# A change to a kernel

A Trainium2 kernel in raw Bass. Each change is traced through the code before it is run; then its result is given, and at the end why.

## The inputs

From the reference program:

~~~python
D_MODEL = 1024
BATCH = 1
SEQ = 512
DEPTH = 1
GRID_W = 64
HEAD_DIM = 64
NA_HEADS = 8
NA_WIN_H = 8
NA_WIN_W = 16
GQA_HEADS = 8
GQA_KV_HEADS = 2
Q_BLOCK = 128
ROPE_THETA = 10000.0
PEER_HEADS = 8
PEER_NKEYS = 128
PEER_EXPERTS = PEER_NKEYS * PEER_NKEYS
PEER_QDIM = 256
PEER_HALF = PEER_QDIM // 2
PEER_TOPK = 16
PEER_CHUNK = 128
EPS = 1e-6
NA_WIDTH = NA_HEADS * HEAD_DIM
GQA_Q_WIDTH = GQA_HEADS * HEAD_DIM
GQA_KV_WIDTH = GQA_KV_HEADS * HEAD_DIM
IN_SPLITS = (NA_WIDTH, NA_WIDTH, NA_WIDTH, GQA_Q_WIDTH, GQA_KV_WIDTH, GQA_KV_WIDTH, D_MODEL, D_MODEL)
IN_WIDTH = sum(IN_SPLITS)
IN_SPLIT_POINTS = tuple(int(p) for p in np.cumsum(IN_SPLITS)[:-1])
PLE_DIM = 256
D_MIX_SSD = D_MODEL
D_MIX_CONV = D_MODEL
D_MIX = D_MIX_SSD + D_MIX_CONV
SSD_HEAD_DIM = 64
SSD_HEADS = D_MIX_SSD // SSD_HEAD_DIM
SSD_GROUPS = 2
HEADS_PER_GROUP = SSD_HEADS // SSD_GROUPS
D_STATE = 64
SSD_CONV_W = 4
CHUNK = 128
SSD_CONV_DIM = D_MIX_SSD + 2 * SSD_GROUPS * D_STATE
SC_CONV_W = 3
def setup_inputs(seed=0):
    out = dict(first_inputs(seed))
    for name, value in second_inputs(seed + 1).items():
        if name != "x":
            out[name + "_2"] = value
    return out
def setup_inputs(seed=0):
    import zlib
    import numpy as np
    out = dict(_drawn_inputs(seed))
    spreads = {}
    factors = {'gqa_q_norm_g': 3.447, 'gqa_k_norm_g': 3.252, 'ssd_conv_b_2': 3.496, 'd_skip_2': 2.843}
    for name, (base, spread) in spreads.items():
        noise = np.random.default_rng([zlib.crc32(name.encode()), seed]).standard_normal(out[name].shape)
        drawn = base * np.exp(spread * noise) if base else spread * noise
        out[name] = jnp.asarray(drawn.astype(out[name].dtype))
    for name, factor in factors.items():
        out[name] = (out[name] * factor).astype(out[name].dtype)
    return out
~~~

## The kernel

This version passes the check below. Parts that the changes do not touch are left out, as marked.

~~~python
from contextlib import ExitStack
import numpy as np
import concourse.bass as bass
from concourse import mybir
F32 = mybir.dt.float32
F32R = mybir.dt.float32r
U32 = mybir.dt.uint32
BF16 = mybir.dt.bfloat16
ALU = mybir.AluOpType
ACT = mybir.ActivationFunctionType
AX = mybir.AxisListType.X
P = 128
SEQ = 512
TT = SEQ // P
D = 1024
KT = D // P
EPS = 1e-6
GRID_W = 64
DH = 64
HEADS = 8
# ... lines 21 to 23 left out
KEYS = 2 * P
KEY0 = (0, P // 2, P + P // 2, SEQ - KEYS)
ROPE_THETA = 10000.0
PK = 128
# ... lines 28 to 30 left out
SLOTS = PH * TOPK
GT = TT - 1
DT = TT - 1
DN = DT * P
RG = 5
# ... lines 36 to 41 left out
Q_TOK = 32
Q_BLK = P // Q_TOK
# ... lines 44 to 48 left out
SG = 2
# ... lines 50 to 53 left out
PLE = 256
NEG = -1.0e30
LOWEST = -3.4028235e38
WBLK = 4096
RING = 3
B_QB, B_KVB, B_VA, B_KA, B_QA = range(5)
# ... lines 60 to 67 stand in the diff
RAW = 4
ZC = 256
I_XBC = 0
I_DT = XBC_TILES // 2
# ... lines 72 to 77 stand in the diff
C_SW = C_CB + XBC_TILES
NCOL = C_SW + KT * SC_W
# ... lines 80 to 95 left out
class Core:
    def __init__(self, nc, ctx, t):
        self.nc, self.t = nc, t
        sb = lambda name, shape, dt=F32: ctx.enter_context(nc.sbuf_tensor(name, shape, dt))
        self.X = sb("x_res", [P, TT, D])
        self.XT = sb("XT", [P, KT, SEQ])
        self.tab = sb("tab_sb", [P, NTAB])
        self.cols = sb("cols_sb", [P, NCOL])
        self.rows = sb("rows_sb", [P, NROW])
        self.ss = sb("ss", [P, TT])
        self.ms = sb("ms", [P, TT])
        self.rn = sb("rn", [P, TT])
        self.half = sb("half", [P, 48])
        self.bank = [ctx.enter_context(nc.psum_tensor(f"bank{i}", [P, 512], F32)) for i in range(8)]
        self.w_loaded = [ctx.enter_context(nc.semaphore(f"w_loaded{i}")) for i in range(RING)]
        self.ur = sb("ur", [P, 2, KT * P])
        self.ar = sb("ar", [P, 2, SEQ])
        self.squared, self.meaned, self.rooted, self.scaled, self.turned, self.out_a, self.out_d = signals(
            nc, ctx, "squared meaned rooted scaled turned out_a out_d")
        self.row_in = signals(nc, ctx, "row_in0 row_in1 row_in2 row_in3")
        self.const_in, self.step = signals(nc, ctx, "const_in step")
        self.steps = 0
        self.xhi, self.xlo, self.whi, self.wlo, self.stored = signals(nc, ctx, "x_hi x_lo w_hi w_lo o_stored")
        self.ident = self.tab[:, T_ID:T_ID + P]
        self.tri = self.tab[:, T_TRI:T_TRI + P]
        self.iota = self.tab[:, T_IOTA:T_IOTA + P]
    def ring(self, ctx, name):
        self.W = ctx.enter_context(self.nc.sbuf_tensor(name, [P, RING, WBLK], F32))
    def w(self, b, n, cols=P):
        return self.W[:, b % RING, 0:n].rearrange("p (k c) -> p k c", c=cols)
    def load_w(self, sp, b):
        sp.dma_start(self.W[:, b % RING, :], self.t["w_stream"][b]).then_inc(self.w_loaded[b % RING], 16)
# ... lines 128 to 131 left out
    def wait_w(self, pe, b):
        pe.wait_ge(self.w_loaded[b % RING], 16 * (b // RING + 1))
def signals(nc, ctx, names):
    return [ctx.enter_context(nc.semaphore(n)) for n in names.split()]
N_FIRST, N_EXPERTS, N_FINAL, N_PRE, N_POST = range(5)
def norm_sums(act, c, src, junk, made=None, at=0):
    for tt in range(TT):
        if made is not None:
            act.wait_ge(made, at + tt + 1)
        act.activation(junk[:, tt], src[:, tt], ACT.Square, accum_out=c.ss[:, tt:tt + 1]).then_inc(c.squared, 1)
def norm_rsqrt(pool, c, n):
    pool.wait_ge(c.squared, (n + 1) * TT)
# ... lines 144 to 161 stand in the diff
        if kt >= 4 and n in HALVES:
            pe.wait_ge(c.xlo, HALVES[n] + kt - 3)
        elif kt >= 4:
            pe.wait_ge(c.out_d if kt % 2 else c.out_a, OUT[n] + kt // 2 - 1)
        for tt in range(TT):
            mm = pe.transpose(c.bank[kt % 4][:, tt * P:(tt + 1) * P], src[:, tt, kt * P:(kt + 1) * P], c.ident)
        mm.then_inc(c.turned, 1)
# ... lines 169 to 192 stand in the diff
        HN = a.y
        Xh, Xl = c.Xh, c.Xl
        Wh = [ctx.enter_context(nc.sbuf_tensor(f"Ih{i}", [P, IN_PIECE], F32R)) for i in range(3)]
        Wl = [ctx.enter_context(nc.sbuf_tensor(f"Il{i}", [P, IN_PIECE], F32R)) for i in range(3)]
# ... lines 197 to 200 left out
        KR = a.y[:, :, 0:P]
        (grp, grp_a, grp_d, set0, hsum, hroot, roped, rturn, rout, rout_d, va_kept, pieced) = signals(
            nc, ctx, "grp grp_a grp_d set0 hsum hroot roped rturn rout rout_d va_kept pieced")
# ... lines 204 to 210 left out
        def piece(i):
            b, part = IN_PIECES[i]
# ... lines 213 to 215 left out
        def project_out(g, copy, sem):
            src = bank(g)
# ... lines 218 to 246 left out
        def _(act):
            copy = lambda o, i, s: act.activation(o, i, ACT.Copy, scale=s)
            def hi(i):
                c.wait_w(act, IN_PIECES[i][0])
                if i - 3 in ends:
                    act.wait_ge(grp, 4 * (ends[i - 3] + 1))
                elif i >= 3:
                    act.wait_ge(pieced, i - 2 - IN_PIECES[i - 3][0])
                act.activation(Wh[i % 3][:], piece(i), ACT.Copy).then_inc(c.whi, 1)
# ... lines 256 to 294 left out
        def _(dve):
            def lo(i):
                dve.wait_ge(c.whi, i + 1)
                dve.tensor_tensor(Wl[i % 3][:], piece(i), Wh[i % 3][:].bitcast(F32), ALU.subtract).then_inc(c.wlo, 1)
# ... lines 299 to 336 left out
            for tt in range(TT):
# ... lines 338 to 341 left out
                for f in range(2):
                    s_f = sin[:, :, f].unsqueeze(1).broadcast_to([P, HR, 2, DH // 4])
                    last = dve.tensor_tensor(halves(S2[:, tt])[:, :, :, f], halves(QK[:, tt])[:, :, :, 1 - f], s_f, ALU.mult)
# ... lines 345 to 347 left out
            for tt in range(TT):
# ... lines 349 to 353 left out
                last = dve.tensor_tensor(KR[:, tt], S1[:, tt, ATT_W:], S2[:, tt, ATT_W:], ALU.add)
# ... lines 355 to 425 left out
        mx = ctx.enter_context(nc.sbuf_tensor("mx", [P, UNITS], F32))
# ... lines 427 to 429 left out
        scored, maxed, negated, expd, turned, pt_a, pt_d, weighed, inverted, y_out, v_placed = signals(
            nc, ctx, "scored maxed negated expd turned2 pt_a pt_d weighed inverted y_out v_place")
# ... lines 432 to 537 left out
        sb = lambda name, shape, dt=F32: ctx.enter_context(nc.sbuf_tensor(name, shape, dt))
        yT, mT = sb("yT", [P, KT, SEQ]), sb("mT", [P, KT, SEQ])
        sg = c.ur[:].rearrange("p r (j t) -> p r j t", j=2)
        Xh, Xl = c.Xh, c.Xl
        PIECE = KT * P
        Wh = [sb(f"Ph{i}", [P, PIECE], F32R) for i in range(2)]
        Wl = [sb(f"Pl{i}", [P, PIECE], F32R) for i in range(2)]
        (grp, gated, halfd, merged, xg, added) = signals(
            nc, ctx, "m_grp gated halved merged x_grp x_added")
# ... lines 547 to 551 left out
        junk = mT[:].rearrange("p a b -> p (a b)").rearrange("p (t d) -> p t d", t=TT)
# ... lines 553 to 555 left out
        def hi(act, i):
            b, src = piece(i)
            c.wait_w(act, b)
            if 2 <= i < GP + 2:
                act.wait_ge(grp, 4 * ((i - 2) // 2) + i % 2 + 1)
            elif i >= GP + 2:
                nh, part = divmod(i - 2 - GP, OP)
                act.wait_ge(xg, nh * OG + (OG if part == OP - 1 else part + 1))
            act.activation(Wh[i % 2][:], src, ACT.Copy).then_inc(c.whi, 1)
        def lo(dve, i):
            dve.wait_ge(c.whi, W_MERGE + i + 1)
            dve.tensor_tensor(Wl[i % 2][:], piece(i)[1], Wh[i % 2][:].bitcast(F32), ALU.subtract).then_inc(c.wlo, 1)
# ... lines 568 to 688 left out
    def __init__(self, c, ctx):
        self.c = c
        i0, i1, i2, self.hied, self.loed, self.done, self.gelud, k0, k1, t0, t1 = signals(
            c.nc, ctx, "u_in0 u_in1 u_in2 u_hi u_lo u_done u_gelud ue_kept0 ue_kept1 ue_tabled0 ue_tabled1")
        self.u_in, self.kept, self.tabled = (i0, i1, i2), (k0, k1), (t0, t1)
        third = c.XT[:, 0:2].rearrange("p a b -> p (a b)")
        self.raw = [x.rearrange("p (k e) -> p k e", e=P) for x in (c.ur[:, 0], c.ur[:, 1], third)]
# ... lines 696 to 710 left out
    def hi(self, act, n, end=PK):
        if n < end:
            act.wait_ge(self.u_in[n % 3], 16 * (n // 3 + 1))
            if n >= 2:
                act.wait_ge(self.done, n - 1)
            act.activation(self.Uh[n % 2][:], self.raw[n % 3], ACT.Copy).then_inc(self.hied, 1)
    def lo(self, dve, n):
        if n < PK:
            dve.wait_ge(self.hied, n + 1)
            dve.tensor_tensor(self.Ul[n % 2][:], self.raw[n % 3], self.Uh[n % 2][:].bitcast(F32), ALU.subtract).then_inc(self.loed, 1)
    def products(self, pe, n, bank, part=0, parts=1):
# ... lines 722 to 726 left out
        h, l, ps = self.Uh[r], self.Ul[r], c.bank[bank + r][:, 0:DN]
# ... lines 728 to 741 left out
    def __init__(self, c, ctx):
        sb = lambda name, shape, dt=F32: ctx.enter_context(c.nc.sbuf_tensor(name, shape, dt))
        self.c = c
        self.x = sb("gx", [P, D])
        self.idx = sb("gidx", [P, SLOTS], U32)
        self.gate = sb("ggate", [P, SLOTS])
        self.hid = sb("ghid", [P, SLOTS])
        self.rows, self.ready, self.gelud, self.gated, self.used = signals(c.nc, ctx, "ga_rows ga_ready ga_gelud ga_gated ga_used")
        self.landed = signals(c.nc, ctx, " ".join(f"ga_in{i}" for i in range(RG)))
    def buffers(self, *rows):
        self.ring = rows
# ... lines 753 to 756 left out
        at = bass.IndirectOffsetOnAxis(ap=self.idx[:, s % SLOTS:s % SLOTS + 1], axis=0)
# ... lines 758 to 772 left out
        sb = lambda name, shape, dt=F32: ctx.enter_context(nc.sbuf_tensor(name, shape, dt))
        Xh, Xl = c.Xh, c.Xl
        Wh = [sb(f"Qh{i}", [P, KT, P], F32R) for i in range(2)]
        Wl = [sb(f"Ql{i}", [P, KT, P], F32R) for i in range(2)]
# ... lines 777 to 821 left out
            def hi(g):
                if g < NQ:
                    c.wait_w(act, B_PQ + g // 4)
                    if g >= 2:
                        act.wait_ge(qg, g - 1)
                    act.activation(Wh[g % 2][:], piece(g), ACT.Copy).then_inc(c.whi, 1)
# ... lines 828 to 838 left out
            def lo(g):
                if g < NQ:
                    dve.wait_ge(c.whi, W_QUERY + g + 1)
                    dve.tensor_tensor(Wl[g % 2][:], piece(g), Wh[g % 2][:].bitcast(F32), ALU.subtract).then_inc(c.wlo, 1)
# ... lines 843 to 866 left out
        first = ctx.enter_context(nc.sbuf_tensor("stage", [P, PK * Q_TOK], F32))
# ... lines 868 to 870 left out
        flat = c.W[:].rearrange("p a b -> p (a b)")
        at = [0]
# ... lines 873 to 893 left out
        part = S2.bitcast(U32).rearrange("p (n s) -> p n s", s=SLOTS)
# ... lines 895 to 1192 left out
def phase_experts(c, early, gat):
# ... lines 1194 to 1202 left out
    with ExitStack() as ctx:
        sb = lambda name, shape, dt=F32: ctx.enter_context(nc.sbuf_tensor(name, shape, dt))
        early.buffers(ctx, "Un")
        A = [sb(f"A{i}", [P, DN]) for i in range(RA)]
        ring = sb("ring", [P, RG, D])
# ... lines 1208 to 1272 left out
        def _(pe):
# ... lines 1274 to 1277 left out
            for p in range(PK):
# ... lines 1279 to 1283 left out
                for tt in range(DT):
                    tok = slice(tt * P, (tt + 1) * P)
                    for nh in range(2):
                        cut, ps = slice(nh * 512, (nh + 1) * 512), out_bank(tt, nh)[:]
# ... lines 1288 to 1331 left out
        def _(dve):
# ... lines 1333 to 1387 left out
            for tt in range(DT):
                for nh in range(2):
# ... lines 1390 to 1408 stand in the diff
        @block.sync
        def _(sp):
            sp.dma_start(nf[:], t["norm_f"]).then_inc(c.const_in, 16)
# ... lines 1412 to 1439 left out
        def _(pe):
            transposes_pe(pe, c, HN, T_PRE)
# ... lines 1442 to 1448 stand in the diff
        self.dt = sb("dt", [P, TT, SH])
        self.adt = sb("adt", [P, TT, SH])
        self.mx = self.xbcT[:, 0:KT].rearrange("p a b -> p (a b)").rearrange("p (t d) -> p t d", t=TT)
def phase_mixer_in(c, m_, raw, Xh, Xl):
# ... lines 1453 to 1460 stand in the diff
        cs = c.ur[:, 1].rearrange("p (r t) -> p r t", r=2)
# ... lines 1462 to 1467 stand in the diff
        NX, NZ = XBC_TILES, D // ZC * TT
        G_DT, G_Z, G_SC = NX, NX + 1, NX + 1 + NZ
        def done(b):
# ... lines 1471 to 1473 left out
                return G_Z + TT * (b - I_DT)
# ... lines 1475 to 1481 stand in the diff
        def _(pool):
# ... lines 1483 to 1485 left out
        def _(pe):
# ... lines 1487 to 1495 left out
            def w(b, stride, at, n):
                return lambda k: tuple(x[b % 2][:, k * stride + at:k * stride + at + n] for x in (Wh, Wl))
# ... lines 1498 to 1513 left out
            for m in range(KT):
# ... lines 1515 to 1520 left out
                for j in range(4):
                    b = I_SC + 2 * m + j // 2
                    pe.wait_ge(c.wlo, W_PRE + b + 1)
                    group(c.bank[4 * (m % 2) + j][:], w(b, P, j % 2 * KT * P, P), x_all).then_inc(grp, 1)
# ... lines 1525 to 1535 stand in the diff
            hi(0)
# ... lines 1537 to 1559 left out
            for m in range(KT):
# ... lines 1561 to 1563 left out
                if m >= 2:
                    act.wait_ge(vdone, m - 1)
                act.activation(cs[:, m % 2], bk[0][:], ACT.Copy).then_inc(c_out, 1)
# ... lines 1567 to 1579 stand in the diff
                    lo(n // 2 + 1)
# ... lines 1581 to 1618 left out
                lo(b)
# ... lines 1620 to 1630 stand in the diff
                lo(I_SC + 2 * m + 2)
                dve.wait_ge(grp, G_SC + 4 * m + 3)
# ... lines 1633 to 1639 stand in the diff
    with ExitStack() as ctx:
        sb = lambda name, shape: ctx.enter_context(nc.sbuf_tensor(name, shape, F32))
# ... lines 1642 to 1651 left out
        cbm = sb("cbm", [P, 2, P])
# ... lines 1653 to 1682 stand in the diff
                    cut = slice(g * GW, (g + 1) * GW)
                    pool.tensor_tensor(heads(y[:, cc, cut]), heads(m_.xs[:, cc, cut]), bc(c.rows[:, R_DSK + g * HG:R_DSK + (g + 1) * HG], SP_),
                                       ALU.mult).then_inc(ydsk, 1)
# ... lines 1686 to 1694 left out
            for v in range(UN):
                cc, g = divmod(v, SG)
                yo = y[:, cc, g * GW:(g + 1) * GW]
# ... lines 1698 to 1706 left out
        def _(pe):
# ... lines 1708 to 1722 left out
            def decays(v):
                cc, g = divmod(v, SG)
                rows, tok = slice(64 * g, 64 * g + 64), slice(cc * P, (cc + 1) * P)
# ... lines 1726 to 1731 left out
                    mm = pe.matmul(c.bank[h // 4][:, (h % 4) * P:(h % 4 + 1) * P], a1, c.tri, start=True, stop=True)
# ... lines 1733 to 1744 stand in the diff
                cc, g = divmod(v, SG)
                rows, tok = slice(64 * g, 64 * g + 64), slice(cc * P, (cc + 1) * P)
# ... lines 1747 to 1760 left out
                if cc + 1 < TT:
                    pe.matmul(c.bank[5][rows, :], bt[:, cc, rows], xdd[:, cc % 2, g * GW:(g + 1) * GW], start=True, stop=True).then_inc(stg, 1)
            for kt in range(KT):
# ... lines 1764 to 1775 stand in the diff
            act.activation(dst[:], dst[:], ACT.Exp).then_inc(e2, 1)
            for cc in range(TT):
                act.wait_ge(turned, cc + 1)
                act.activation(m_.xs[:, cc, 0:512], c.bank[0][:], ACT.Copy).then_inc(x_out, 1)
                act.activation(bt[:, cc], c.bank[2][:, 0:P], ACT.Copy).then_inc(x_out, 1)
            for i in range(UN + 2):
# ... lines 1782 to 1784 left out
                v = i - 2
# ... lines 1786 to 1806 stand in the diff
            dve.wait_ge(e2, 1)
            for g in range(SG):
# ... lines 1809 to 1821 left out
            for v in range(UN):
# ... lines 1823 to 1828 stand in the diff
                dve.wait_ge(ydsk, v + 1)
                if cc >= 1:
                    dve.wait_ge(offd, 2 * (cc - 1) + g + 1)
                    link(dve.tensor_tensor(heads(tmp[:]), heads(c.bank[4][:]), bc(eacs[:, cc, g * HG:(g + 1) * HG], SP_), ALU.mult))
# ... lines 1833 to 1838 stand in the diff
                        dve.tensor_copy(st[:], c.bank[5][:]).then_inc(stv, 1)
                    else:
                        st3 = st[:].rearrange("p (h w) -> p h w", w=SP_)
                        dve.wait_ge(offd, 2 * cc)
# ... lines 1843 to 1848 stand in the diff
                cc, g = divmod(v, SG)
                cut = slice(g * GW, (g + 1) * GW)
                last = dve.scalar_tensor_tensor(out=y[:, cc, cut], in0=y[:, cc, cut], scalar=sgn[:, 2, v:v + 1], in1=nrm[:, cut],
# ... lines 1852 to 1879 stand in the diff
                sp.wait_ge(xo, g + 1)
                sp.dma_start(out[:, tt, nh * 512:(nh + 1) * 512], c.X[:, tt, nh * 512:(nh + 1) * 512]).then_inc(c.stored, 16)
# ... lines 1882 to 1899 stand in the diff
                    mm = pe.matmul(c.bank[4 + g % 4][:], pT[:, k, tt * P:(tt + 1) * P], ple[:, k, nh * 512:(nh + 1) * 512],
                                   start=k == 0, stop=k == PLE // P - 1)
                mm.then_inc(pg, 1)
# ... lines 1903 to 1927 stand in the diff
# ... lines 1928 to 1930 left out
        def _(pool):
# ... lines 1932 to 1938 stand in the diff
                dve.tensor_tensor(mx, c.bank[g][:], mx, ALU.add).then_inc(out0, 1)
            dve.wait_ge(c.rooted, N_POST + 1)
            dve.wait_ge(c.const_in, CONST_POST)
            for tt in range(TT):
# ... lines 1943 to 1953 stand in the diff
# ... lines 1954 to 1957 left out
class Attention:
    def __init__(self, c, ctx):
        self.y = ctx.enter_context(c.nc.sbuf_tensor("y", [P, TT, 2 * ATT_W], F32))
    def inputs(self, c, ctx):
        sb = lambda name, shape: ctx.enter_context(c.nc.sbuf_tensor(name, shape, F32))
# ... lines 1963 to 1969 left out
def build(nc, t, upto=99):
    with ExitStack() as ctx:
        c = Core(nc, ctx, t)
        with ExitStack() as tmp:
            c.Xh, c.Xl = (tmp.enter_context(nc.sbuf_tensor(n, [P, KT, SEQ], F32R)) for n in ("XH", "XL"))
# ... lines 1975 to 1995 left out
# ... lines 1996 to 2011 stand in the diff
# ... lines 2012 to 2017 left out
def _rows(w, cols, k=None):
    w = w[:, cols]
    return w.reshape(w.shape[0] // P, P, w.shape[1]).transpose(1, 0, 2)
def _tables():
# ... lines 2022 to 2027 left out
    tok = np.arange(SEQ)
# ... lines 2029 to 2038 left out
def _bias(rpb):
    rows = SEQ // GRID_W
    col, row = np.arange(SEQ) // rows, np.arange(SEQ) % rows
# ... lines 2042 to 2044 left out
        at, keys = np.arange(q * P, (q + 1) * P), np.arange(KEY0[q], KEY0[q] + KEYS)
# ... lines 2046 to 2050 left out
def pack(x, norm1_g, w_in, na_rpb, gqa_q_norm_g, gqa_k_norm_g, w_proj_a, w_proj_b, w_out, norm2_g,
         peer_w_q, peer_sub_keys, peer_u, peer_v, norm_f_g, p_2, norm_pre_2, norm_post_2, w_in_2,
         ssd_conv_w_2, ssd_conv_b_2, dt_bias_2, a_log_2, d_skip_2, ssd_norm_2, sc_conv_w_2, w_out_2,
# ... lines 2054 to 2060 stand in the diff
            n = w.shape[1] * w.shape[2]
            to[b, :, at:at + n] = w.reshape(P, n)
            at += n
    put_in = lambda b, *parts: put(b, *parts, to=blocks_in)
    cut = lambda a, n: slice(a, a + n)
# ... lines 2066 to 2068 left out
    for m in range(KT):
# ... lines 2070 to 2072 left out
        for i, js in enumerate(((2, 0), (1, 3))):
            put_in(I_SC + 2 * m + i, *[_rows(w2, cut(s0 + D * j + P * m, P)) for j in js])
# ... lines 2075 to 2082 stand in the diff
        put_in(I_XBC + b, _rows(w2, cut(2 * P * b, 2 * P)))
# ... lines 2084 to 2087 left out
    col = lambda v: v.reshape(-1, P).T
    cols = np.zeros((P, NCOL), np.float32)
    for at, v in ((C_G1, norm1_g[0]), (C_G2, norm2_g[0]), (C_GPRE, norm_pre_2[0]), (C_CB, ssd_conv_b_2[0])):
# ... lines 2091 to 2122 left out
~~~

## The check

Each version is built for the chip and then run in the instruction-level simulator with its race detector on. The run must end, and the outputs must be finite and agree with the reference within bounds. A version can fail by a data race, a semaphore race, a deadlock, NaN or inf, wrong values, a read of memory that it has not written, or a refusal by the build. The simulator fills memory that was never written with NaN and refuses most reads of bytes that still belong to an earlier tile. The race detector takes semaphore waits and drains, with what follows from them, as order. Queue order serves between TensorE's matmuls and transposes, except in the row-tile case below; on another engine it does not order a compute instruction's write after an earlier compute instruction's read, whatever the distance. It also counts as data races, when nothing orders them, two engines on one PSUM bank and 32-partition quadrant, reads included; two matmuls from different row tiles of one tiling mode into one bank and quadrant; and two Pool instructions in which different Q7 cores both read or both write the same 16 partitions, the cores being counted from each operand's start partition. A wait on an engine's compute instruction covers its earlier compute instructions. Most reads of SBUF or PSUM bytes last written under another tensor's name are refused, padding included.

## Change 1, to the kernel above

~~~diff
--- before.py
+++ after.py
@@ -60,8 +60,9 @@
 B_MERGE = 5
 B_OUT = B_MERGE + KT
 B_PQ = B_OUT + 2
-B_MIX = B_PQ + 4
-B_PLE = B_MIX + 4
+B_CONV = B_PQ + 4
+B_SSD = B_CONV + 1
+B_PLE = B_SSD + 2
 B_GATE = B_PLE + 1
 NB = B_GATE + 2
 WIN = 2048
@@ -72,6 +73,8 @@
 I_Z = I_DT + 1
 I_SC = I_Z + D // ZC
 NI = I_SC + 2 * KT
+PARTS = 4
+PART = WBLK // PARTS
 C_G1, C_G2, C_GPRE = 0, KT, 2 * KT
 C_CW = 3 * KT
 C_CB = C_CW + XBC_TILES * CONV_W
@@ -144,18 +147,21 @@
     pool.tensor_scalar(c.ms[:], c.ss[:], 1.0 / D, EPS, ALU.mult, ALU.add).then_inc(c.meaned, 1)
     pool.wait_ge(c.meaned, n + 1)
     pool.tensor_tensor(c.rn[:], c.ms[:], c.half[:, 0:TT], ALU.pow).then_inc(c.rooted, 1)
-S_PROJECT, S_MERGED, S_EXPERTS, S_PRE = (KT * i for i in range(4))
+S_PROJECT, S_MERGED, S_EXPERTS, S_PRE, S_CONV, S_SCAN, S_POST = (KT * i for i in range(7))
 IN_PIECE = 512
 IN_PIECES = [(b, part) for b in range(5) for part in range(4 if b == B_KVB else 8)]
 W_MERGE = len(IN_PIECES)
 W_QUERY = W_MERGE + 2 * KT + 2 * 4
 W_PRE = W_QUERY + 2 * PH
+W_CONV = W_PRE + NI + 2
+W_SSD, W_GATE = W_CONV + PARTS, W_CONV + 3 * PARTS
 T_FIRST, T_MERGE, T_EXPERTS, T_PRE, T_SCAN, T_POST = range(6)
-OUT = {T_MERGE: 0, T_SCAN: KT // 2, T_POST: KT}
-HALVES = {T_FIRST: S_PROJECT, T_EXPERTS: S_EXPERTS, T_PRE: S_PRE}
+OUT = {T_MERGE: 0}
+HALVES = {T_FIRST: S_PROJECT, T_EXPERTS: S_EXPERTS, T_PRE: S_PRE, T_SCAN: S_SCAN, T_POST: S_POST}
 SCALED = {T_FIRST: TT, T_EXPERTS: 2 * TT, T_PRE: 3 * TT, T_POST: 4 * TT}
 CONST_FIRST, CONST_GAIN2, CONST_KEYS, CONST_FINAL, CONST_SSD, CONST_POST = 48, 64, 80, 96, 112, 128
 ROWS_X, ROWS_BIAS, ROWS_V, ROWS_RAW = (0,) * RAW, (1, 1, 1, 1), (5, 5, 1, 1), tuple(PK // RAW + n for n in (5, 5, 1, 1))
+ROWS_MIX = tuple(ROWS_RAW[i] + sum(b % RAW == i for b in range(NI + 2)) for i in range(RAW))
 def transposes_pe(pe, c, src, n):
     pe.wait_ge(c.scaled, SCALED[n])
     for kt in range(KT):
@@ -169,24 +175,19 @@
 def transposed_pe(pe, c, n):
     pe.wait_ge(c.out_a, OUT[n] + KT // 2)
     pe.wait_ge(c.out_d, OUT[n] + KT // 2)
-def gains_act(act, c, col, n):
-    for kt in range(0, KT, 2):
-        act.wait_ge(c.turned, n * KT + kt + 1)
-        act.activation(c.XT[:, kt], c.bank[kt % 4][:], ACT.Copy, scale=1.0 if col is None else c.cols[:, col + kt:col + kt + 1]).then_inc(c.out_a, 1)
-def gains_dve(dve, c, col, n):
-    for kt in range(1, KT, 2):
-        dve.wait_ge(c.turned, n * KT + kt + 1)
-        gain = 1.0 if col is None else c.cols[:, col + kt:col + kt + 1]
-        dve.tensor_scalar(c.XT[:, kt], c.bank[kt % 4][:], gain, None, ALU.mult).then_inc(c.out_d, 1)
 def halves_act(act, c, col, n, Xh):
     for kt in range(KT):
         act.wait_ge(c.turned, n * KT + kt + 1)
-        act.activation(Xh[:, kt], c.bank[kt % 4][:], ACT.Copy, scale=c.cols[:, col + kt:col + kt + 1]).then_inc(c.xhi, 1)
+        gain = 1.0 if col is None else c.cols[:, col + kt:col + kt + 1]
+        act.activation(Xh[:, kt], c.bank[kt % 4][:], ACT.Copy, scale=gain).then_inc(c.xhi, 1)
 def halves_dve(dve, c, col, n, Xh, Xl):
     for kt in range(KT):
         dve.wait_ge(c.xhi, HALVES[n] + kt + 1)
-        dve.scalar_tensor_tensor(out=Xl[:, kt], in0=c.bank[kt % 4][:], scalar=c.cols[:, col + kt:col + kt + 1],
-                                 in1=Xh[:, kt].bitcast(F32), op0=ALU.mult, op1=ALU.subtract).then_inc(c.xlo, 1)
+        if col is None:
+            dve.tensor_tensor(Xl[:, kt], c.bank[kt % 4][:], Xh[:, kt].bitcast(F32), ALU.subtract).then_inc(c.xlo, 1)
+        else:
+            dve.scalar_tensor_tensor(out=Xl[:, kt], in0=c.bank[kt % 4][:], scalar=c.cols[:, col + kt:col + kt + 1],
+                                     in1=Xh[:, kt].bitcast(F32), op0=ALU.mult, op1=ALU.subtract).then_inc(c.xlo, 1)
 def phase_project(c, a):
     nc, t = c.nc, c.t
     with ExitStack() as ctx:
@@ -1390,19 +1391,18 @@
                     xs = c.X[:, tt, nh * 512:(nh + 1) * 512]
                     dve.tensor_tensor(xs, out_bank(tt, nh)[:], xs, ALU.add)
 class Raw:
-    def __init__(self, c, ctx):
-        own = ctx.enter_context(c.nc.sbuf_tensor("w_raw", [P, 2, WIN], F32))
+    def __init__(self, c, own):
         xt = c.XT[:].rearrange("p a b -> p (a b)")
         self.c = c
-        self.slot = [own[:, 0], own[:, 1], xt[:, 0:WIN], xt[:, WIN:2 * WIN]]
+        self.slot = [own[:, 0:WIN], own[:, WIN:2 * WIN], xt[:, 0:WIN], xt[:, WIN:2 * WIN]]
     def load(self, sp, b):
         sp.dma_start(self.slot[b % RAW], self.c.t["w_mixer"][b]).then_inc(self.c.row_in[b % RAW], 16)
     def wait(self, act, b):
         act.wait_ge(self.c.row_in[b % RAW], 16 * (ROWS_RAW[b % RAW] + b // RAW + 1))
-def phase_between(c, raw, Xh, Xl):
+def phase_between(c, m_, raw, Xh, Xl):
     nc, t = c.nc, c.t
     with ExitStack() as ctx:
-        HN = ctx.enter_context(nc.sbuf_tensor("HN2", [P, TT, D], F32))
+        HN = m_.zs
         nf = ctx.enter_context(nc.sbuf_tensor("nf", [P, D], F32))
         xnorm, xready = signals(nc, ctx, "b_xnorm b_xready")
         block = ctx.enter_context(nc.Block())
@@ -1442,7 +1442,9 @@
 class Mixer:
     def __init__(self, nc, ctx):
         sb = lambda name, shape: ctx.enter_context(nc.sbuf_tensor(name, shape, F32))
-        self.yscT = sb("yscT", [P, KT, SEQ])
+        split = lambda name, shape: ctx.enter_context(nc.sbuf_tensor(name, shape, F32R))
+        self.yh, self.yl = split("yh", [P, KT, SEQ]), split("yl", [P, KT, SEQ])
+        self.wh, self.wl = split("wh", [P, WBLK]), split("wl", [P, WBLK])
         self.xs = sb("xs", [P, TT, D])
         self.zs = sb("zs", [P, TT, D])
         self.xbcT = sb("xbcT", [P, XBC_TILES, SEQ])
@@ -1453,8 +1455,7 @@
     nc = c.nc
     with ExitStack() as ctx:
         sb = lambda name, shape, dt=F32: ctx.enter_context(nc.sbuf_tensor(name, shape, dt))
-        Wh = [sb(f"Wh{i}", [P, WIN], F32R) for i in range(2)]
-        Wl = [sb(f"Wl{i}", [P, WIN], F32R) for i in range(2)]
+        Wh, Wl = ([x[:, i * WIN:(i + 1) * WIN] for i in range(2)] for x in (m_.wh, m_.wl))
         pad = sb("pad", [P, 2, CONV_W - 1 + SEQ])
         pad2 = sb("pad2", [P, 2, SC_W - 1 + SEQ])
         cv = c.ur[:, 0].rearrange("p (r t) -> p r t", r=2)
@@ -1462,6 +1463,7 @@
         sp_ = cv[:, 0, 0:6 * TT * SH].rearrange("p (a t h) -> p a t h", a=6, t=TT)
         aneg = cv[:, 1, 0:SH]
         zz = c.ar
+        yo = cv
         zero, grp, padded, convd, silud, dto, c_out, z_out, vdone, aexp, sexp, sln, sstep = signals(
             nc, ctx, "n_zero n_grp n_padded n_convd n_silud n_dt_out n_c_out n_z_out n_done n_aexp n_sexp n_sln n_sstep")
         block = ctx.enter_context(nc.Block())
@@ -1475,7 +1477,7 @@
             return G_SC + 2 * (b - I_SC + 1)
         @block.sync
         def _(sp):
-            for b in range(RAW, NI):
+            for b in range(RAW, NI + 2):
                 sp.wait_ge(c.wlo, W_PRE + b - RAW + 1)
                 raw.load(sp, b)
         @block.gpsimd
@@ -1525,11 +1527,11 @@
         @block.scalar
         def _(act):
             def hi(b):
-                if b < NI:
+                if b <= NI:
                     raw.wait(act, b)
                     if b >= 2:
                         act.wait_ge(grp, done(b - 2))
-                    act.activation(Wh[b % 2][:], raw.slot[b % RAW], ACT.Copy).then_inc(c.whi, 1)
+                    act.activation(Wh[b % 2], raw.slot[b % RAW], ACT.Copy).then_inc(c.whi, 1)
             def silu(n):
                 act.wait_ge(convd, n + 1)
                 act.activation(m_.xbcT[:, n], cv[:, n % 2], ACT.Silu, bias=c.cols[:, C_CB + n:C_CB + n + 1]).then_inc(silud, 1)
@@ -1567,13 +1569,18 @@
                 hi(I_SC + 2 * m + 2)
                 act.wait_ge(grp, G_SC + 4 * m + 4)
                 act.activation(zz[:, m % 2], bk[3][:], ACT.Silu).then_inc(z_out, 1)
+                act.wait_ge(vdone, m + 1)
+                act.activation(m_.yh[:, m], yo[:, m % 2], ACT.Copy).then_inc(c.xhi, 1)
         @block.vector
         def _(dve):
             link = lambda ins: c.link(dve, ins)
             def lo(b):
-                if b < NI:
+                if b <= NI:
                     dve.wait_ge(c.whi, W_PRE + b + 1)
-                    dve.tensor_tensor(Wl[b % 2][:], raw.slot[b % RAW], Wh[b % 2][:].bitcast(F32), ALU.subtract).then_inc(c.wlo, 1)
+                    dve.tensor_tensor(Wl[b % 2], raw.slot[b % RAW], Wh[b % 2].bitcast(F32), ALU.subtract).then_inc(c.wlo, 1)
+            def lo_y(m):
+                dve.wait_ge(c.xhi, S_CONV + m + 1)
+                dve.tensor_tensor(m_.yl[:, m], yo[:, m % 2], m_.yh[:, m].bitcast(F32), ALU.subtract).then_inc(c.xlo, 1)
             lo(0)
             for n in range(NX):
                 if n % 2 == 0:
@@ -1620,11 +1627,13 @@
             for m in range(KT):
                 bk = c.bank[4 * (m % 2):4 * (m % 2) + 4]
                 lo(I_SC + 2 * m + 1)
+                if m >= 1:
+                    lo_y(m - 1)
                 dve.wait_ge(grp, G_SC + 4 * m + 2)
                 dve.wait_ge(c_out, m + 1)
                 link(dve.tensor_tensor(pad2[:, m % 2, SC_W - 1:], bk[1][:], cs[:, m % 2], ALU.mult))
                 tap = lambda k: c.cols[:, C_SW + m * SC_W + k:C_SW + m * SC_W + k + 1]
-                o = m_.yscT[:, m]
+                o = yo[:, m % 2]
                 link(dve.tensor_scalar(o, pad2[:, m % 2, 0:SEQ], tap(0), None, ALU.mult))
                 for k in range(1, SC_W):
                     link(dve.scalar_tensor_tensor(out=o, in0=pad2[:, m % 2, k:k + SEQ], scalar=tap(k), in1=o, op0=ALU.mult, op1=ALU.add))
@@ -1633,7 +1642,8 @@
                 link(dve.tensor_tensor(o, bk[2][:], o, ALU.mult))
                 dve.wait_ge(z_out, NZ + m + 1)
                 dve.tensor_tensor(o, o, zz[:, m % 2], ALU.mult).then_inc(vdone, 1)
-def phase_scan(c, m_):
+            lo_y(KT - 1)
+def phase_scan(c, m_, raw):
     nc, t = c.nc, c.t
     GW = HG * SP_
     UN = TT * SG
@@ -1653,30 +1663,40 @@
         st = sb("st", [P, GW])
         tmp = sb("tmp", [P, GW])
         sgn = sb("sgn", [P, 3, UN])
-        nrm = sb("nrm", [P, D])
+        sq = sb("sq", [P, GW])
+        own = sb("w_conv", [P, PARTS - 1, PART])
+        flat = c.ar[:].rearrange("p a b -> p (a b)")
+        piece = [own[:, 0], own[:, 1], own[:, 2], flat]
+        nrm = flat
+        part = lambda x, i: x[:, i * PART:(i + 1) * PART]
+        first = slice(WIN, 2 * WIN)
+        ssd_raw, ssd_raw2 = (x[:].rearrange("p t d -> p (t d)") for x in (m_.xs, m_.zs))
         y = c.XT[:].rearrange("p a b -> p (a b)").rearrange("p (t d) -> p t d", t=TT)
         (pooled, turned, x_out, x_outd, cums, cum_out, decs, e2, unit, masked, mexp, mt, xdok,
-         diag, offd, stg, yv, stv, ydsk, yz, ysq, yroot, yn, halfd, half_out) = signals(
+         diag, offd, stg, yv, stv, ydsk, yz, ysq, yroot, yn, halfd, half_out, freed) = signals(
             nc, ctx, "s_pooled s_turned s_x_out s_x_outd s_cums s_cum_out s_decs s_e2 s_unit s_masked "
-            "s_mexp s_mt s_xd s_diag s_off s_states s_yv s_stv s_ydsk s_yz s_ysq s_yroot s_yn s_half s_half_out")
+            "s_mexp s_mt s_xd s_diag s_off s_states s_yv s_stv s_ydsk s_yz s_ysq s_yroot s_yn s_half s_half_out s_freed")
         block = ctx.enter_context(nc.Block())
         BT, CT = m_.xbcT[:, KT], m_.xbcT[:, KT + 1]
-        yT = lambda kt: m_.xs[:].rearrange("p t d -> p (t d)")[:, kt * SEQ:(kt + 1) * SEQ]
         adt = m_.adt
         heads = lambda x: x.rearrange("p (h w) -> p h w", w=SP_)
-        tmp2 = lambda v: m_.xs[:, v // SG, v % SG * GW:(v % SG + 1) * GW]
         @block.sync
         def _(sp):
-            sp.dma_start(nrm[:], t["ssd_norm"]).then_inc(c.const_in, 16)
-            for b in range(B_MIX, B_MIX + RING):
-                c.load_w(sp, b)
-            for nh in range(2):
-                sp.wait_ge(halfd, TT * (nh + 1))
-                c.load_w(sp, B_MIX + RING + nh)
+            for i in range(PARTS):
+                sp.dma_start(piece[i], t["w_stream"][B_CONV][:, i * PART:(i + 1) * PART]).then_inc(c.row_in[i], 16)
+            sp.wait_ge(c.wlo, W_CONV + PARTS)
+            sp.dma_start(nrm, t["ssd_norm"]).then_inc(c.const_in, 16)
+            sp.wait_ge(xdok, 2 * TT)
+            sp.wait_ge(ydsk, UN)
+            sp.dma_start(ssd_raw, t["w_stream"][B_SSD]).then_inc(c.row_in[0], 16)
+            sp.wait_ge(yz, UN)
+            sp.dma_start(ssd_raw2, t["w_stream"][B_SSD + 1]).then_inc(c.row_in[1], 16)
         @block.gpsimd
         def _(pool):
             pool.memset(ones[:], 1.0).then_inc(pooled, 1)
             def chunk(cc):
+                if cc == 0:
+                    pool.wait_ge(c.wlo, W_PRE + NI + 2)
                 pool.wait_ge(x_out, 2 * cc + 2)
                 pool.wait_ge(x_outd, cc + 1)
                 for g in range(SG):
@@ -1733,12 +1753,20 @@
                 mm.then_inc(cums, 1)
             def half(v):
                 nh, tt = divmod(v, TT)
-                w = c.w(B_MIX + nh, KT * 512, 512)
-                c.wait_w(pe, B_MIX + nh)
+                tok = slice(tt * P, (tt + 1) * P)
                 if v >= 2:
                     pe.wait_ge(half_out, v - 1)
                 for k in range(KT):
-                    mm = pe.matmul(c.bank[6 + v % 2][:], m_.yscT[:, k, tt * P:(tt + 1) * P], w[:, k], start=k == 0, stop=k == KT - 1)
+                    if nh == 0 and k % 4 == 0:
+                        pe.wait_ge(c.wlo, W_PRE + NI + k // 4 + 1)
+                    elif nh == 1 and k % 2 == 0:
+                        pe.wait_ge(c.wlo, W_CONV + k // 2 + 1)
+                    cut, ps = slice(k * 512, (k + 1) * 512), c.bank[6 + v % 2][:]
+                    pe.matmul(ps, m_.yh[:, k, tok], m_.wh[:, cut], start=k == 0, stop=False)
+                    pe.matmul(ps, m_.yh[:, k, tok], m_.wl[:, cut], start=False, stop=False)
+                    mm = pe.matmul(ps, m_.yl[:, k, tok], m_.wh[:, cut], start=False, stop=k == KT - 1)
+                    if tt == TT - 1 and k % 2 == 1 and k < KT - 1:
+                        mm.then_inc(freed, 1)
                 mm.then_inc(halfd, 1)
             decays(0)
             for v in range(UN):
@@ -1764,12 +1792,20 @@
                 if kt == 0:
                     pe.wait_ge(yn, TT)
                 if kt >= 4:
-                    pe.wait_ge(c.out_d if kt % 2 else c.out_a, OUT[T_SCAN] + kt // 2 - 1)
+                    pe.wait_ge(c.xlo, S_SCAN + kt - 3)
                 for tt in range(TT):
                     mm = pe.transpose(c.bank[kt % 4][:, tt * P:(tt + 1) * P], y[:, tt, kt * P:(kt + 1) * P], c.ident)
                 mm.then_inc(c.turned, 1)
         @block.scalar
         def _(act):
+            def hi(n, i, src):
+                if i < PARTS - 1:
+                    act.wait_ge(freed, n * (PARTS - 1) + i + 1)
+                else:
+                    act.wait_ge(halfd, (n + 1) * TT)
+                act.activation(part(m_.wh, i), src, ACT.Copy).then_inc(c.whi, 1)
+            raw.wait(act, NI + 1)
+            act.activation(m_.wh[:, first], raw.slot[(NI + 1) % RAW], ACT.Copy).then_inc(c.whi, 1)
             act.wait_ge(decs, 1)
             act.activation(eacs[:], acs[:, 0], ACT.Exp)
             act.activation(etot[:], acs[:, 1], ACT.Exp)
@@ -1786,21 +1822,32 @@
                 if v >= 0:
                     cc, g = divmod(v, SG)
                     act.wait_ge(yz, v + 1)
-                    act.activation(tmp2(v), y[:, cc, g * GW:(g + 1) * GW], ACT.Square, accum_out=sgn[:, 0, v:v + 1]).then_inc(ysq, 1)
+                    act.activation(sq[:], y[:, cc, g * GW:(g + 1) * GW], ACT.Square, accum_out=sgn[:, 0, v:v + 1]).then_inc(ysq, 1)
+                if i == TT:
+                    for n in range(PARTS):
+                        act.wait_ge(c.row_in[n], 16 * (ROWS_MIX[n] + 1))
+                        hi(0, n, piece[n])
+                if i == UN:
+                    act.wait_ge(c.row_in[0], 16 * (ROWS_MIX[0] + 2))
+                    for n in range(PARTS):
+                        hi(1, n, part(ssd_raw, n))
                 if 1 <= i <= UN:
                     nh, tt = divmod(i - 1, TT)
                     act.wait_ge(halfd, i)
                     act.activation(m_.mx[:, tt, nh * 512:(nh + 1) * 512], c.bank[6 + (i - 1) % 2][:], ACT.Copy).then_inc(half_out, 1)
-            for kt in range(0, KT, 2):
-                act.wait_ge(c.turned, T_SCAN * KT + kt + 1)
-                act.activation(yT(kt), c.bank[kt % 4][:], ACT.Copy).then_inc(c.out_a, 1)
+            halves_act(act, c, None, T_SCAN, m_.yh)
         @block.vector
         def _(dve):
             link = lambda ins: c.link(dve, ins)
+            def lo(at, i, src):
+                dve.wait_ge(c.whi, at + i + 1)
+                dve.tensor_tensor(part(m_.wl, i), src, part(m_.wh, i).bitcast(F32), ALU.subtract).then_inc(c.wlo, 1)
             dve.wait_ge(cums, 1)
             dve.tensor_copy(acs[:].rearrange("p a t h -> p (a t h)"), c.bank[3][:, 0:2 * TT * SH]).then_inc(cum_out, 1)
             dve.wait_ge(cum_out, 1)
             dve.tensor_tensor(dst[:], acs[:, 1], acs[:, 0], ALU.subtract).then_inc(decs, 1)
+            dve.wait_ge(c.whi, W_PRE + NI + 2)
+            dve.tensor_tensor(m_.wl[:, first], raw.slot[(NI + 1) % RAW], m_.wh[:, first].bitcast(F32), ALU.subtract).then_inc(c.wlo, 1)
             for cc in range(TT):
                 dve.wait_ge(turned, cc + 1)
                 dve.tensor_copy(m_.xs[:, cc, 512:], c.bank[1][:]).then_inc(x_outd, 1)
@@ -1823,6 +1870,9 @@
                 cc, g = divmod(v, SG)
                 if v + 1 < UN:
                     decays(v + 1)
+                if v == TT:
+                    lo(W_CONV, 2, piece[2])
+                    lo(W_CONV, 3, piece[3])
                 dve.wait_ge(mexp, v + 1)
                 dve.tensor_tensor(E[:, v % 2], E[:, v % 2], mid(cbm[:, v % 2], HG), ALU.mult).then_inc(mt, 1)
                 yo = y[:, cc, g * GW:(g + 1) * GW]
@@ -1833,6 +1883,9 @@
                     link(dve.tensor_tensor(yo, yo, tmp[:], ALU.add))
                 dve.wait_ge(diag, v + 1)
                 dve.tensor_tensor(yo, c.bank[3][:], yo, ALU.add).then_inc(yv, 1)
+                if v == TT - 1:
+                    lo(W_CONV, 0, piece[0])
+                    lo(W_CONV, 1, piece[1])
                 if g == SG - 1 and cc + 1 < TT:
                     dve.wait_ge(stg, 2 * cc + 2)
                     if cc == 0:
@@ -1843,6 +1896,8 @@
                         dve.wait_ge(stv, cc)
                         link(dve.tensor_tensor(st3, st3, bc(dec[:, cc], SP_), ALU.mult))
                         dve.tensor_tensor(st[:], c.bank[5][:], st[:], ALU.add).then_inc(stv, 1)
+            for n in range(PARTS):
+                lo(W_SSD, n, part(ssd_raw, n))
             dve.wait_ge(yroot, 1)
             dve.wait_ge(c.const_in, CONST_SSD)
             for v in range(UN):
@@ -1852,28 +1907,32 @@
                                                 op0=ALU.mult, op1=ALU.mult)
                 if g == SG - 1:
                     last.then_inc(yn, 1)
-            for kt in range(1, KT, 2):
-                dve.wait_ge(c.turned, T_SCAN * KT + kt + 1)
-                dve.tensor_copy(yT(kt), c.bank[kt % 4][:]).then_inc(c.out_d, 1)
+            halves_dve(dve, c, None, T_SCAN, m_.yh, m_.yl)
 def phase_mixer_out(c, m_):
     nc, t = c.nc, c.t
     with ExitStack() as ctx:
-        pT = ctx.enter_context(nc.sbuf_tensor("pT_sb", [P, PLE // P, SEQ], F32))
-        npost = ctx.enter_context(nc.sbuf_tensor("npost", [P, D], F32))
         gt = ctx.enter_context(nc.sbuf_tensor("gt", [P, 2, 512], F32))
+        wh2, wl2 = (ctx.enter_context(nc.sbuf_tensor(n, [P, WBLK], F32R)) for n in ("wh2", "wl2"))
+        xt = c.XT[:].rearrange("p a b -> p (a b)")
+        pT = xt[:, 0:D].rearrange("p (k s) -> p k s", s=SEQ)
+        ple = xt[:, D:3 * D].rearrange("p (k d) -> p k d", d=D)
+        npost = c.ar[:].rearrange("p a b -> p (a b)")
+        junk = (c.ur[:, 0], c.ur[:, 1], xt[:, 3 * D:], m_.xbcT[:, KT:].rearrange("p a b -> p (a b)"))
+        part = lambda x, i: x[:, i * PART:(i + 1) * PART]
+        raw0, raw1 = (x[:].rearrange("p t d -> p (t d)") for x in (m_.xs, m_.zs))
         (in0, grp, out0, s1, s2, pg, gg, gsig, xo) = signals(
             nc, ctx, "o_in0 o_grp o_out o_s1 o_s2 o_pg o_gg o_gsig o_xo")
         block = ctx.enter_context(nc.Block())
-        yssdT = m_.xs[:].rearrange("p t d -> p (t d)").rearrange("p (k s) -> p k s", k=KT)
-        MX, junk = m_.mx, m_.zs
+        MX = m_.mx
         GR = 2 * TT
         @block.sync
         def _(sp):
-            sp.dma_start(pT[:], t["pT"]).then_inc(in0, 16)
-            sp.dma_start(npost[:], t["norm_post"]).then_inc(c.const_in, 16)
-            for nh in range(2):
-                sp.wait_ge(grp, TT * (nh + 1))
-                c.load_w(sp, B_GATE + nh)
+            sp.dma_start(raw0, t["w_stream"][B_GATE]).then_inc(c.row_in[0], 16)
+            sp.dma_start(pT, t["pT"]).then_inc(in0, 16)
+            sp.dma_start(ple, t["w_stream"][B_PLE][:, 0:PLE // P * D].rearrange("p (k d) -> p k d", d=D)).then_inc(in0, 16)
+            sp.dma_start(npost, t["norm_post"]).then_inc(c.const_in, 16)
+            sp.wait_ge(c.wlo, W_SSD + 2 * PARTS)
+            sp.dma_start(raw1, t["w_stream"][B_GATE + 1]).then_inc(c.row_in[1], 16)
             out = t["out"].rearrange("(t p) d -> p t d", p=P)
             for g in range(GR):
                 nh, tt = divmod(g, TT)
@@ -1882,18 +1941,24 @@
             sp.wait_ge(c.stored, 16 * GR)
         @block.tensor
         def _(pe):
-            for nh in range(2):
-                b = B_MIX + 2 + nh
-                c.wait_w(pe, b)
-                w = c.w(b, KT * 512, 512)
-                for tt in range(TT):
-                    for k in range(KT):
-                        mm = pe.matmul(c.bank[4 * nh + tt][:], yssdT[:, k, tt * P:(tt + 1) * P], w[:, k], start=k == 0, stop=k == KT - 1)
-                    mm.then_inc(grp, 1)
+            def product(ps, tok, at, n, x=None):
+                wh, wl = ((m_.wh, m_.wl), (wh2, wl2))[n]
+                for k in range(KT):
+                    if k % 2 == 0:
+                        pe.wait_ge(c.wlo, at + k // 2 + 1)
+                    if x is not None:
+                        pe.wait_ge(c.xlo, x + k + 1)
+                    cut = slice(k * 512, (k + 1) * 512)
+                    pe.matmul(ps, m_.yh[:, k, tok], wh[:, cut], start=k == 0, stop=False)
+                    pe.matmul(ps, m_.yh[:, k, tok], wl[:, cut], start=False, stop=False)
+                    mm = pe.matmul(ps, m_.yl[:, k, tok], wh[:, cut], start=False, stop=k == KT - 1)
+                return mm
+            for g in range(GR):
+                nh, tt = divmod(g, TT)
+                tok = slice(tt * P, (tt + 1) * P)
+                product(c.bank[4 * nh + tt][:], tok, W_SSD + nh * PARTS, nh).then_inc(grp, 1)
             pe.wait_ge(out0, GR)
-            pe.wait_ge(in0, 16)
-            c.wait_w(pe, B_PLE)
-            ple = c.w(B_PLE, PLE // P * D, D)
+            pe.wait_ge(in0, 32)
             def embed(g):
                 nh, tt = divmod(g, TT)
                 for k in range(PLE // P):
@@ -1903,25 +1968,33 @@
             for g in range(4):
                 embed(g)
             transposes_pe(pe, c, c.X, T_POST)
-            transposed_pe(pe, c, T_POST)
             for g in range(GR):
                 nh, tt = divmod(g, TT)
-                if tt == 0:
-                    c.wait_w(pe, B_GATE + nh)
                 if g >= 4:
                     pe.wait_ge(xo, g - 3)
                     pe.wait_ge(gsig, g - 3)
                 tok = slice(tt * P, (tt + 1) * P)
-                w = c.w(B_GATE + nh, KT * 512, 512)
-                for k in range(KT):
-                    mm = pe.matmul(c.bank[g % 4][:], c.XT[:, k, tok], w[:, k], start=k == 0, stop=k == KT - 1)
-                mm.then_inc(gg, 1)
+                product(c.bank[g % 4][:], tok, W_GATE + nh * PARTS, nh, S_POST if g == 0 else None).then_inc(gg, 1)
                 if g >= 4:
                     embed(g)
         @block.scalar
         def _(act):
-            norm_sums(act, c, MX, junk, out0, TT)
-            gains_act(act, c, None, T_POST)
+            def hi(to, i, src):
+                act.activation(part(to, i), part(src, i), ACT.Copy).then_inc(c.whi, 1)
+            act.wait_ge(c.row_in[1], 16 * (ROWS_MIX[1] + 2))
+            for i in range(PARTS):
+                hi(wh2, i, raw1)
+            act.wait_ge(c.row_in[0], 16 * (ROWS_MIX[0] + 3))
+            act.wait_ge(grp, TT)
+            for i in range(PARTS):
+                hi(m_.wh, i, raw0)
+            for tt in range(TT):
+                act.wait_ge(out0, TT + tt + 1)
+                act.activation(junk[tt], MX[:, tt], ACT.Square, accum_out=c.ss[:, tt:tt + 1]).then_inc(c.squared, 1)
+            halves_act(act, c, None, T_POST, m_.yh)
+            act.wait_ge(c.row_in[1], 16 * (ROWS_MIX[1] + 3))
+            for i in range(PARTS):
+                hi(wh2, i, raw1)
             for g in range(GR):
                 act.wait_ge(gg, g + 1)
                 if g >= 2:
@@ -1932,7 +2005,15 @@
             norm_rsqrt(pool, c, N_POST)
         @block.vector
         def _(dve):
+            def lo(to, hi, i, src, at):
+                dve.wait_ge(c.whi, at + i + 1)
+                dve.tensor_tensor(part(to, i), part(src, i), part(hi, i).bitcast(F32), ALU.subtract).then_inc(c.wlo, 1)
+            for i in range(PARTS):
+                lo(wl2, wh2, i, raw1, W_SSD + PARTS)
             for g in range(GR):
+                if g == TT:
+                    for i in range(PARTS):
+                        lo(m_.wl, m_.wh, i, raw0, W_GATE)
                 nh, tt = divmod(g, TT)
                 mx = MX[:, tt, nh * 512:(nh + 1) * 512]
                 dve.wait_ge(grp, g + 1)
@@ -1943,11 +2024,13 @@
                 dve.tensor_scalar(MX[:, tt], MX[:, tt], c.rn[:, tt:tt + 1], None, ALU.mult).then_inc(s1, 1)
             for tt in range(TT):
                 dve.wait_ge(s1, tt + 1)
-                dve.tensor_tensor(MX[:, tt], MX[:, tt], npost[:], ALU.mult).then_inc(s2, 1)
+                dve.tensor_tensor(MX[:, tt], MX[:, tt], npost, ALU.mult).then_inc(s2, 1)
             for tt in range(TT):
                 dve.wait_ge(s2, tt + 1)
                 dve.tensor_tensor(c.X[:, tt], c.X[:, tt], MX[:, tt], ALU.add).then_inc(c.scaled, 1)
-            gains_dve(dve, c, None, T_POST)
+            halves_dve(dve, c, None, T_POST, m_.yh, m_.yl)
+            for i in range(PARTS):
+                lo(wl2, wh2, i, raw1, W_GATE + PARTS)
             for g in range(GR):
                 nh, tt = divmod(g, TT)
                 xs = c.X[:, tt, nh * 512:(nh + 1) * 512]
@@ -1996,16 +2079,14 @@
         with ExitStack() as mix:
             m_ = Mixer(nc, mix)
             with ExitStack() as first:
-                raw = Raw(c, first)
+                raw = Raw(c, m_.xs[:].rearrange("p t d -> p (t d)"))
                 halves = [first.enter_context(nc.sbuf_tensor(n, [P, KT, SEQ], F32R)) for n in ("X2h", "X2l")]
                 if upto >= 7:
-                    phase_between(c, raw, *halves)
+                    phase_between(c, m_, raw, *halves)
                 if upto >= 8:
                     phase_mixer_in(c, m_, raw, *halves)
             if upto >= 9:
-                c.ring(mix, "W2")
-                if upto >= 9:
-                    phase_scan(c, m_)
+                phase_scan(c, m_, raw)
                 if upto >= 10:
                     phase_mixer_out(c, m_)
         if upto < 10:
@@ -2054,7 +2135,7 @@
          w_ple_gate_2, w_ple_proj_2):
     w_in, w2 = w_in[0], w_in_2[0]
     blocks = np.zeros((NB, P, WBLK), np.float32)
-    blocks_in = np.zeros((NI, P, WIN), np.float32)
+    blocks_in = np.zeros((NI + 2, P, WIN), np.float32)
     def put(b, *parts, to=blocks):
         at = 0
         for w in parts:
@@ -2075,8 +2156,9 @@
     for b in range(2):
         put(B_OUT + b, _rows(w_out[0], cut(512 * b, 512)))
         put(B_GATE + b, _rows(w_ple_gate_2[0], cut(512 * b, 512)))
-        for k in range(2):
-            put(B_MIX + 2 * (1 - k) + b, _rows(w_out_2[0][D * k:D * (k + 1)], cut(512 * b, 512)))
+        put(B_SSD + b, _rows(w_out_2[0][0:D], cut(512 * b, 512)))
+        put_in(NI + b, _rows(w_out_2[0][D + D // 2 * b:D + D // 2 * (b + 1)], cut(0, 512)))
+    put(B_CONV, _rows(w_out_2[0][D:], cut(512, 512)))
     for b in range(4):
         put(B_PQ + b, _rows(peer_w_q[0], cut(512 * b, 512)))
     for b in range(I_DT):
~~~

### Trace

1. The diff, in order.
 - Constants: `B_CONV`, `B_SSD`, `PARTS`, `PART`; new S_/W_ counts; `OUT` loses T_SCAN and T_POST, and `HALVES` gains them; `ROWS_MIX`.
 - `gains_act` and `gains_dve` go; `halves_act`/`halves_dve` accept `col is None`.
 - `Raw` slots 0 and 1 move to `m_.xs`, and `HN` moves to `m_.zs`.
 - Mixer: `yscT` becomes `yh`/`yl`, plus `wh`/`wl`.
 - `phase_mixer_in`: loads to block NI+1, split output `yo`.
 - `phase_scan`: pieces in `own` and `c.ar`, `sq`, split products, `freed`, SSD weights staged in `xs`/`zs`.
 - `phase_mixer_out`: `wh2`/`wl2`, `pT`/`ple` in XT, split products, `transposed_pe` for T_POST removed.
 - build and pack: two more mixer blocks, repacked `w_out_2`.

2. Weight counters. XBC_TILES is 1280/128 = 10, so I_DT=5, I_Z=6, I_SC=10, NI=26. `hi(b)` with `b <= NI` runs b=0..26, where m=7 calls `hi(I_SC + 16)` = `hi(26)`. The scan adds block 27, which gives 28 = NI+2 = W_CONV−W_PRE. Conv adds 4, SSD half 0 adds 4, `wh2` adds 4, and W_GATE = W_CONV+12. The counts agree.

3. Does the split weight buffer get overwritten early? `hi(26)` waits `grp` at `done(24)` = G_SC+30 and writes `wh[:, 0:2048]`, k 0..3. Block 27 writes `wh[:, 2048:]` in the scan, after the previous Block's products. `pack` puts rows D..D+511 and D+512..D+1023, columns 0:512, in those blocks, which is what `half` with nh=0 reads. Closed.

4. `yo` in mixer_in. It aliases `cv`, with two slots. DVE at m calls `lo_y(m-1)`, which waits `xhi` at S_CONV+m, before writing slot m%2. That slot was last read by `lo_y(m-2)` on DVE and by ACT at m-2, which xhi ≥ S_CONV+m-1 covers. ACT waits `vdone` at m+1 before reading. The later `lo_y` covers the earlier ACT read. Closed.

5. XT in the scan. Block 27 sits in `xt[:, WIN:2*WIN]`, and `y` is XT too. Pool writes `y` only after `pool.wait_ge(c.wlo, W_PRE + NI + 2)`, which follows both the ACT and the DVE reads. Blocks 24 and 25 in `xs` were consumed before the scan writes it. Closed.

6. Semaphore sharing on `row_in[3]`. Block 27 increments it, loaded in mixer_in after `c.wlo` reaches W_PRE+24, and no printed line there waits for it. The scan's sync stream then issues `piece[3]` on `c.row_in[3]` with no wait in front. ACT's `raw.wait(act, NI + 1)` wants 16*(ROWS_RAW[3]+7). Could `piece[3]`'s increments help meet it? The Trainium skill on DMA says two DMAs in flight that share a semaphore can do that, and that completion is not FIFO per issuing engine. Whether the end of a Block settles outstanding DMAs is not printed. This stays a possible semaphore race.

7. Scan slots later on. `nrm` into `ar` follows `wlo` W_CONV+4, so `piece[3]` has been read. `ssd_raw` over `xs` follows `xdok` 8 and `ydsk` 8, and `ssd_raw2` over `zs` follows `yz` 8. The `row_in[0]` and `row_in[1]` reuse follows waits on the earlier loads through `wlo`. Closed.

8. `freed`: nh=0, tt=3 increments at k=1,3,5, reaching 3, and nh=1 reaches 6. `hi(n,i)` waits n*3+i+1, and the last part waits `halfd` 4 or 8. At i=4 ACT needs half(3), which needs `half_out` 2, reached at i=2. DVE runs `lo` 0 and 1 at v=3 and `lo` 2 and 3 at v=4, after `decays`. half(4) needs all four. The printed lines show no cycle; PE lines 1747 to 1760 are left out.

9. End of the scan. Transposes for kt ≥ 4 wait `c.xlo` at S_SCAN+kt-3, so bank kt%4 was read by both ACT (`xhi`) and DVE. `yh` is overwritten only after ACT saw `halfd` 8. Closed.

10. mixer_out, `wh2` reuse. ACT writes the gate halves into `m_.wh` after `grp` ≥ TT, and rewrites `wh2` after out0 8, hence grp 8. sp reloads raw1 after `wlo` W_SSD+8. `yh`/`yl` are overwritten at T_POST after every grp product. Closed. New tensors there are 36 KiB where the W2 ring of 48 KiB went; the scan's total cannot be formed from the printed lines.

11. mixer_out, what replaced `transposed_pe(pe, c, T_POST)`. The old wait held PE until every transposed bank had been read. Now `transposes_pe(pe, c, c.X, T_POST)` is followed directly by `product(c.bank[g % 4][:], ..., S_POST if g == 0 else None)`. The transposes use bank kt%4, so kt=0 and kt=4 are both in bank 0. kt=4 goes in after xlo ≥ S_POST+1, and kt=7 after xlo ≥ S_POST+4, which says only that kt=0..3 have been read.

12. Does the first gate product wait for bank 0's reader? For g=0, k=0 the waits are `c.wlo` ≥ W_GATE+1, a count which comes from the earlier DVE loop, and `c.xlo` ≥ S_POST+1. Both are met once the kt=7 transpose has issued. The next instruction is `pe.matmul(ps, m_.yh[:, 0, tok], ..., start=True)` with ps = bank 0. Bank 0 still holds kt=4, which ACT reads into `Xh[:, 4]` and DVE reads into `Xl[:, 4]`, finishing only at xlo S_POST+5. That count is waited for only at k=4, after twelve matmuls have written the bank.

13. Could something else order it? `turned` orders the reads after the transpose, not the matmul after the reads. `gg`, `xo` and `gsig` are waited for only when g ≥ 4. The `wlo` count for half 0 of the gate belongs to work before `scaled`, so it brings no later order. The Trainium skill on PSUM names a TensorE write with a ScalarE or VectorE read in one bank and quadrant as a collision. Banks 1 to 3 are safe, because g=0 reaches xlo S_POST+8 at k=7 before g=1 starts.

14. Weighing. Step 12 is unordered on every schedule: a PE write to bank 0 against ACT's and DVE's reads of the kt=4 transpose. Overwritten values would also spoil the gate. The `row_in[3]` sharing in step 6 lies earlier in the program but depends on how Block exit treats a DMA. The forecast is a data race on PSUM bank 0 in the output phase, with a semaphore race as the second possibility.

Verdict before the run: it fails with a data race (chance of passing: 6 in 100).

### Result

The version failed with a semaphore race.

~~~text
SemaphoreRace: SP (I-20071) increments semaphore 113:row_in3 from 640 to 656 and is not ordered after Activation (I-20648)'s wait for it >= 640, which can be met by SP (I-17929) (incremented it to 640) and also by this update: on hardware the wait may pass after either.
~~~

## Trying a fix

Step 6 found it: 640 is 16*(33+6+1), block 27's count on `row_in3`, and SP's update to 656 is `piece[3]`. SP needs that same wait before issuing the pieces. The PSUM bank 0 overlap of steps 11 and 12 is mended too.

~~~diff
--- before.py
+++ after.py
@@ -1683,4 +1683,5 @@
         @block.sync
         def _(sp):
+            raw.wait(sp, NI + 1)
             for i in range(PARTS):
                 sp.dma_start(piece[i], t["w_stream"][B_CONV][:, i * PART:(i + 1) * PART]).then_inc(c.row_in[i], 16)
@@ -1969,4 +1970,5 @@
                 embed(g)
             transposes_pe(pe, c, c.X, T_POST)
+            pe.wait_ge(c.xlo, S_POST + KT // 2 + 1)
             for g in range(GR):
                 nh, tt = divmod(g, TT)
~~~

SP issues `piece[3]` only after all increments that ACT's wait for 640 counts, so the update to 656 follows them. Block 27's DMA depends on nothing in the scan, so no cycle arises. PE now waits for `xlo` S_POST+5, after both reads of the kt=4 transpose; the later k waits cover banks 1 to 3. The remaining risks are left-out readers of `cv`, the repeated writes of `sq` and the order of `half` in left-out PE lines. Chance of passing: 77 in 100.

The patched version failed with a data race.

~~~text
RaceCondition: Single-core race (core 0)
WRITE(sq) without proper synchronization with prior op WRITE(sq) which is Activation instruction #1242, but this WRITE is only synchronized with Activation instructions through #1239.
Prior Instruction I-20675 : ACT Activation wait:S[s_yz]>=1 out=[dt.float32@sq_set:[[512, 128], [1, 512]], dt.float32@sgn_set:[[24, 128], [1, 1]]] in=[dt.float32@XT_set:[[4096, 128], [1, 512]], 0, 1, 0] func=ActivationFunctionType.Square  update:S[s_ysq]++1
Current Instruction I-20681 : ACT Activation wait:S[s_yz]>=2 out=[dt.float32@sq_set:[[512, 128], [1, 512]], dt.float32@sgn_set+1:[[24, 128], [1, 1]]] in=[dt.float32@XT_set+512:[[4096, 128], [1, 512]], 0, 1, 0] func=ActivationFunctionType.Square  update:S[s_ysq]++1
~~~

### A second try, on top of the first

The `row_in3` race is gone, and the run now reaches a fault which that one hid. The bank 0 repair lies in a later phase, not yet reached. The message names two ACT Squares, at `s_yz` 1 and 2, which both write the whole of `sq`. The second is ordered only after ACT instructions through #1239, and the first is #1242. Waiting `yz` at v+1 orders Pool and DVE work, not the previous Square. The change set this off by replacing `tmp2(v)`, a separate part of `m_.xs` for each v, with the single `sq`. ACT needs a wait on its own completed Square; `ysq` already counts them, so Square v must wait for v. Returning to `tmp2` would collide with the SSD weights staged in `xs`. The other printed scratch, `junk[tt]`, has four separate parts and needs nothing.

~~~diff
--- before.py
+++ after.py
@@ -1824,4 +1824,6 @@
                     cc, g = divmod(v, SG)
                     act.wait_ge(yz, v + 1)
+                    if v >= 1:
+                        act.wait_ge(ysq, v)
                     act.activation(sq[:], y[:, cc, g * GW:(g + 1) * GW], ACT.Square, accum_out=sgn[:, 0, v:v + 1]).then_inc(ysq, 1)
                 if i == TT:
~~~

Square v now follows the completion of Square v-1, so every pair of writes to `sq` is ordered. The wait is met by an earlier ACT instruction alone and cannot close a cycle. Elsewhere repeated writes of `wh`, `wl`, `wh2` and `wl2` pass through PE's counts. What remains unproved is the left-out placement of `half` against the weight splits at i = 4, what `xdok` counts, and the output phase, which has not yet run. Chance of passing: 80 in 100.

The patched version passed the check.

The runs confirm the `row_in3` and `sq` repairs: the `row_in3` race gave way to the `sq` race, and then the check passed; no chip ran the patched version. The patch cures both. `raw.wait(sp, NI + 1)` also holds back pieces 0 to 2, which gives up their overlap with block 27's load and orders more than needed. No run tested the `xlo` wait alone. "Pool and DVE work" rests on left-out lines for what increments `yz`.

## Why change 1 failed

Of two DMAs' increments on one semaphore, one that a wait did not count is safe only when it is ordered after the wait or after the increments that the wait counted; the message reports the pair that had neither order. Before the change the raw loads stopped at block 25, all consumed inside `phase_mixer_in`, and the scan's weights used `w_loaded`. The Trainium skill on DMA agrees that two in-flight DMAs sharing a semaphore can let a wait pass before the first has landed. A chip could therefore read a partly landed slot, though block 27's head start makes it a matter of timing (not run).

The second run gives the rule for `sq`: the detector did not accept ACT's queue order between two writes of the same bytes. The later one needs a wait that follows the earlier one's completion. `tmp2(v)` had needed none, since each unit wrote its own place. No printed line reads `sq`, so nothing shown says that a missing order there could change an output.

The trace in hindsight. Step 6 held the fault, with the right lines and the right 16*(ROWS_RAW[3]+7), but it was left as "a possible semaphore race" pending what Block exit does with a DMA, and step 14 ranked it second. No printed wait on `row_in[3]` lay between the two loads, which was enough to rank it first: it is met in the scan, before the output phase.

Step 1 listed `sq`, yet no step tested its reuse, and the second run stopped there.

The fault of step 12 still looks likely: the g=0 product waits only for xlo S_POST+1 before writing bank 0. The patched version waits for S_POST+5 first, so it does not have that fault. Neither failing run names such a pair, and the passing run does not show that this wait was needed.

Step 10 counts `gt` as new; the new tensors are `wh2` and `wl2`, 32 KiB. Step 13 errs on `gg`: PE only increments it, and ACT waits for it at every g; PE's waits under g ≥ 4 are on `xo` and `gsig`. Its conclusion stands.

To carry over. When a change queues another DMA on a semaphore that an earlier phase's load also increments, check that the issuing queue waits on something that follows the consumer's wait for the first load, or on that load's own full count, even across a Block boundary. When a change folds separate scratch places into one buffer, check that each write is ordered after the earlier writes and reads of those bytes, on the same engine too, by waits or drains and what follows from them; among compute instructions, queue order alone serves only between TensorE's, except across row tiles.
